# A change to a kernel

A Trainium2 kernel in raw Bass. Each change is traced through the code before it is run; then its result is given, and at the end why.

## The inputs

From the reference program:

~~~python
D_MODEL = 1024
BATCH = 1
SEQ = 512
DEPTH = 2
N_META = 16
H_A = 4
QK_NOPE = 128
QK_ROPE = 64
V_DIM = 128
Q_LORA = 256
KV_LORA = 128
ROPE_THETA = 10000.0
Q_BLOCK = 128
H_B = 8
N_B = 64
RW = H_B * N_B
DECAY_LORA = 64
AAA_LORA = 64
GATE_LORA = 128
VRES_LORA = 32
RWKV_GN_EPS = 64e-5
MIX = H_A * V_DIM + RW
MLA_COLS = Q_LORA + KV_LORA + QK_ROPE
RWKV_COLS = 3 * RW + 2 * DECAY_LORA + 2 * AAA_LORA + GATE_LORA
IN_COLS = MLA_COLS + RWKV_COLS
N_GROUPS = 4
EXPERTS_PER_GROUP = 8
N_EXPERTS = N_GROUPS * EXPERTS_PER_GROUP
TOP_K = 2
E_HID = 256
MOE_BLOCK = 128
DN_ALPHA = (2 * DEPTH) ** 0.25
DN_BETA = (8 * DEPTH) ** -0.25
LN_EPS = 1e-5
RMS_EPS = 1e-6
DEPTH_2 = 1
CTX_LEN = 256
GRID_W = 64
HEAD_DIM = 64
BRANCH_WIDTH = 512
N_BRANCH = 3
A_HEADS = 8
A_KV_HEADS = 2
WINDOW = 128
B_HEADS = 8
B_KV_HEADS = 2
C_HEADS = 4
C_DK = 128
C_DV = 128
CHUNK = 64
BLOCK = 128
D_FF = 2816
CONV_W = 3
AXIS_ROPE_DIM = HEAD_DIM // 2
N_MOD = 6
EPS = 1e-6
NEG_BIG = -1e30
def setup_inputs(seed=0):
    out = dict(first_inputs(seed))
    for name, value in second_inputs(seed + 1).items():
        if name != "x":
            out[name + "_2"] = value
    return out
def setup_inputs(seed=0):
    import zlib
    import numpy as np
    out = dict(_drawn_inputs(seed))
    spreads = {}
    factors = {'mla_q_norm': 7.266,
     'mla_kv_norm': 4.391,
     'mla_out_norm': 6.364,
     'rwkv_w2': 3.988,
     'rwkv_k_k': 8.0,
     'rwkv_k_a': 4.52,
     'rwkv_gn_g': 8.0,
     'rwkv_gn_b': 8.0,
     'rwkv_v0': 2.859,
     'moe_b_group': 8.0,
     'moe_b_expert': 8.0,
     'ctx_2': 4.554,
     'b_mod_2': 2.849,
     'norm_mix_2': 7.13,
     'norm_ffn_2': 9.616,
     'sink_a_2': 8.0,
     'qn_b_2': 8.0,
     'kn_b_2': 8.0,
     'gn_c_2': 8.0,
     'b_dw_2': 22.762}
    for name, (base, spread) in spreads.items():
        noise = np.random.default_rng([zlib.crc32(name.encode()), seed]).standard_normal(out[name].shape)
        drawn = base * np.exp(spread * noise) if base else spread * noise
        out[name] = jnp.asarray(drawn.astype(out[name].dtype))
    for name, factor in factors.items():
        out[name] = (out[name] * factor).astype(out[name].dtype)
    return out
~~~

## The kernel

This version passes the check below. Parts that the changes do not touch are left out, as marked.

~~~python
from contextlib import ExitStack
import numpy as np
import concourse.bass as bass
from concourse import mybir
P = 128
D = 1024
KD = D // P
SEQ, META = 512, 16
T = SEQ + META
TC = 88
NC1 = T // TC
HT = T // 2
# ... lines 13 to 15 left out
H_B, N_B = 8, 64
# ... lines 17 to 37 left out
WC = 48
WN = T // WC
WLEVELS = 6
# ... lines 41 to 43 left out
CTX = 256
LT, CT = SEQ // P, CTX // P
# ... lines 46 to 84 left out
class Kernel:
# ... lines 86 to 91 left out
    def sb(self, name, shape, dt=F32, stack=None, side="left"):
        return (stack or self.top).enter_context(self.nc.sbuf_tensor(name, shape, dt, side=side))
    def stage(self, *names, also=(), settle=False):
        return Stage(self, names, also, settle)
# ... lines 96 to 98 left out
class Stage:
    def __init__(self, k, names, also=(), settle=False):
        self.k, self.names, self.also, self.settle = k, names, list(also), settle
    def __enter__(self):
# ... lines 103 to 106 left out
        self.sems = [k.pool_sems[n] if n in k.pool_sems else
                     self.stack.enter_context(k.nc.semaphore(f"{n}_{self.i}")) for n in self.names]
        self.block = k.nc.Block()
# ... lines 110 to 258 left out
def turn_mods(k, pe, flat, bank, n=0):
    for q in range(4):
        for m in range(2):
            at = 4 * n + 2 * m
# ... lines 263 to 276 left out
def prelude(k, a):
# ... lines 278 to 286 left out
    with ExitStack() as tmp:
        def sb(name, shape, dt=F32):
            return k.sb(name, shape, dt, stack=tmp)
# ... lines 290 to 293 left out
        sq = sb("emb_sq", [TC, 2, D])
        st = sb("emb_st", [TC, 4, NC1])
        pos = sb("pos", [P, T], I32)
        ang = sb("ang", [P, T])
        half_turn = sb("turn", [P, T])
# ... lines 299 to 309 stand in the diff
            @block.sync
            def _(sp):
                sp.dma_start(k.par2[:, :], a["par2"]).then_inc(par_in, 16)
                sp.dma_start(k.cst[:, :], a["k_cst"]).then_inc(par_in, 16)
                sp.dma_start(rows[0:META, 0, :], a["meta_tokens"]).then_inc(x_in[0], 16)
# ... lines 315 to 318 left out
                sp.dma_start(k.ident, a["k_ident"]).then_inc(consts_in, 16)
                for dst, src in ((k.ones[:, :], "k_ones"), (k.ones_d, "k_ones_d"), (k.ones_h, "k_ones_h"),
                                 (k.rot1[:, :], "k_rot1"), (k.rot2[:, :], "k_rot2")):
                    sp.dma_start(dst, a[src]).then_inc(consts_in, 16)
                sp.dma_start(pos[:, META:T], a["positions"].to_broadcast([P, SEQ])).then_inc(pos_in, 16)
                def stream(n):
                    g = SOON_MODS[n]
# ... lines 326 to 345 stand in the diff
                gp.iota(pos[:, 0:META], pattern=[[1, META]], base=-META, channel_multiplier=0).then_inc(pos_set, 1)
                gp.memset(k.level[:, :, :, :], 0).then_inc(blanked, 1)
                gp.memset(k.tri2[:, :, :, :], 0.0).then_inc(blanked, 1)
                gp.memset(k.eye2[:, :], 0.0).then_inc(blanked, 1)
                gp.memset(k.reset[:, :], 1.0).then_inc(blanked, 1)
                gp.wait_ge(blanked, 4)
                gp.memset(k.reset[:, 0:T].rearrange("p (c n) -> p c n", n=WC)[:, :, 0:1], 0.0)
                gp.memset(k.reset[:, T:T + 1], 0.0)
                gp.memset(k.mod[:, 2 * KD:4 * KD, :], 0.0).then_inc(late_clear, 1)
            @block.tensor
            def _(pe):
# ... lines 357 to 364 left out
                pe.wait_ge(ps_clear, 1)
                pe.wait_ge(c_done, 1)
                pe.wait_ge(consts_in, 16 * 6)
# ... lines 368 to 380 left out
            def _(act):
                act.wait_ge(par_in, 32)
                c0 = COL2["c"]
                act.activation(k.c_silu[:, :, :], k.par2[:, c0:c0 + 2 * KD].rearrange("p (v t) -> p t v", v=2),
                               ACT.Silu).then_inc(c_done, 1)
                def square(j):
                    act.wait_ge(centred, j + 1)
                    if j >= 2:
                        act.wait_ge(emb_squared, j - 1)
                    act.activation(sq[:, j % 2, :], rows[:, j, :], ACT.Square, bias=st[:, 1, j:j + 1],
                                   accum_out=st[:, 2, j:j + 1]).then_inc(emb_squared, 1)
                    act.wait_ge(emb_squared, j + 1)
                    act.activation(st[:, 3, j:j + 1], st[:, 2, j:j + 1], ACT.Sqrt, bias=k.eps("ln")[0:TC, :],
                                   scale=1.0 / D).then_inc(emb_root, 1)
                def copy_rows(j):
                    act.wait_ge(emb_turned, j + 1)
                    for f in range(ACT_TILES):
                        to, src = place(j, f)
# ... lines 399 to 413 left out
            def _(dve):
# ... lines 415 to 427 left out
                def copy_rows(j):
                    dve.wait_ge(emb_turned, j + 1)
                    for f in range(ACT_TILES, KD):
                        to, src = place(j, f)
# ... lines 432 to 464 left out
def rms_scale(k, name, parts, width, ones, eps, scratch, stat):
# ... lines 466 to 468 left out
    half = cols // 2
# ... lines 470 to 499 left out
def rope(k, name, tiles, rot, cos, sin, tmp):
    nc, ps = k.nc, k.ps
    cols = tiles[0].shape[-1]
    half = cols // 2
# ... lines 504 to 524 left out
def mix_in(k, a, li):
    nc, ps = k.nc, k.ps
    scale = float(NOPE + ROPE) ** -0.5
    U, HALVES, EARLY, PER = H_A * NC1, 2 * UT, 6, 3
    w = a["w_in"][bass.ds(li, 1), :, :].rearrange("a (t p) n -> p (a t) n", p=P)
    uq = a["mla_w_uq"][bass.ds(li, 1), :, :].rearrange("a (t p) (h c) -> (a t) p h c", p=P, h=H_A)
    with ExitStack() as tmp:
        def sb(name, shape):
            return k.sb(name, shape, stack=tmp)
# ... lines 534 to 536 left out
        ring = [sb(f"win{z}", [P, KD, 512 if z == 0 else PER * P]) for z in range(2)]
        pad = sb("pad", [P, T + 2])
        sq = sb("mla_sq", [P, 3, T])
        st = sb("mla_st", [P, 2, T])
# ... lines 541 to 552 left out
            return by_act[t], sum(x == by_act[t] for x in by_act[:t + 1])
        def two(t):
            return ps[:, 2 * (t % 3):2 * (t % 3) + 2, 0:HT]
        PAIRS = U // 2
        def unit(i):
# ... lines 558 to 568 stand in the diff
            @block.sync
            def _(sp):
                for i, landed in ((0, win_mla), (KD // 2, win_rest)):
                    of = slice(i, i + KD // 2)
                    sp.dma_start(ring[0][:, of, 0:MLA_COLS], w[:, of, 0:MLA_COLS]).then_inc(landed, 16)
                    sp.dma_start(ring[0][:, of, MLA_COLS:512], w[:, of, MLA_COLS - ROPE:MLA_COLS]).then_inc(landed, 16)
                sp.dma_start(k.par1[:, :], a["par1"][bass.ds(li, 1), :, :].rearrange("a p n -> (a p) n")
                             ).then_inc(par_in, 16)
                def strip(s):
                    c0 = MLA_COLS + s * PER * P
                    sp.dma_start(ring[(s + 1) % 2][:, :, 0:PER * P], w[:, :, c0:c0 + PER * P]
                                 ).then_inc(win_in[s % 2], 16)
                strip(0)
                for t in range(2):
                    sp.dma_start(w_uq[:, t, 0:H_A * NOPE].rearrange("p (h c) -> p h c", h=H_A),
                                 uq[t, :, :, 0:NOPE]).then_inc(uq_in, 16)
                    sp.dma_start(w_uq[:, t, H_A * NOPE:].rearrange("p (h c) -> p h c", h=H_A),
                                 uq[t, :, :, NOPE:]).then_inc(uq_in, 16)
                sp.dma_start(w_ukv[:, :], a["mla_w_ukv"][bass.ds(li, 1), :, :].rearrange("a p n -> (a p) n")
                             ).then_inc(uq_in, 16)
                for dst, src in ((k.w2, a["rwkv_w2"][bass.ds(li, 1), :, :, :].rearrange("a d r n -> (a d r) n")),
                                 (k.a2, a["rwkv_a2"][bass.ds(li, 1), :, :, :].rearrange("a d r n -> (a d r) n")),
                                 (k.g2, a["rwkv_g2"][bass.ds(li, 1), :, :].rearrange("a p n -> (a p) n"))):
                    sp.dma_start(dst[:, :], src).then_inc(rest_in, 16)
                sp.dma_start(k.router[:, :, :], a["router"][bass.ds(li, 1), :, :].rearrange(
                    "a (t p) n -> p (a t) n", p=P)).then_inc(rest_in, 16)
                for b in (0, N_B):
                    sp.dma_start(k.router_b[b:b + NR, :], a["router_b"][bass.ds(li, 1), :].rearrange("a n -> n a")
                                 ).then_inc(rest_in, 16)
                sp.dma_start(k.before[:, :], a["k_tri"][:, 0, :]).then_inc(rest_in, 16)
                sp.dma_start(k.iota[:, :], a["k_iota"]).then_inc(rest_in, 16)
                sp.dma_start(k.tok[:, :], a["k_tok"]).then_inc(rest_in, 16)
                for s in range(1, UT // PER):
                    if s == 1:
                        sp.wait_ge(lat_made, 4)
# ... lines 604 to 609 stand in the diff
                for part in range(2):
                    pe.wait_ge((win_mla, win_rest)[part], 32)
                    for m in range(4):
                        for h in range(2):
                            for i in range(part * KD // 2, (part + 1) * KD // 2):
                                last = pe.matmul(ps[:, 2 * m + h, 0:HT], lhsT=ring[0][:, i, m * P:(m + 1) * P],
                                                 rhs=k.h[:, i, h * HT:(h + 1) * HT], start=(i == 0), stop=(i == KD - 1))
                        if part:
                            last.then_inc(lat_made, 1)
                def fill(x):
# ... lines 620 to 624 left out
                    else:
                        pe.wait_ge(lat_kept, 4)
                    for i in range(KD):
                        last = pe.matmul(ps[:, 7, 0:HT], lhsT=ring[(s + 1) % 2][:, i, o:o + P],
                                         rhs=k.h[:, i, h * HT:(h + 1) * HT], start=(i == 0), stop=(i == KD - 1))
                    last.then_inc(filled, 1)
                def sums(bank, tiles):
                    pe.wait_ge(squared, tiles[-1] + 1)
# ... lines 633 to 637 left out
                    last.then_inc(summed, 1)
# ... lines 639 to 644 left out
                pe.wait_ge(uq_in, 16 * 5)
# ... lines 646 to 729 left out
            def _(act):
# ... lines 731 to 752 left out
                def keep(u):
                    j, y = unit(u)[1], u // 6
                    at = slice(j % 3 * TC, (j % 3 + 1) * TC)
# ... lines 756 to 771 left out
            def _(dve):
# ... lines 773 to 794 left out
                for n in range(2):
                    dve.wait_ge(root, n + 1)
                    chain(dve.reciprocal(st[:, n, :], st[:, n, :]))
                    for i in ((0, 1), (2,))[n]:
                        gain = k.p1("q_norm", i) if i < 2 else k.p1("kv_norm")
# ... lines 800 to 828 left out
                def store(x):
                    h, half = piece(x)
# ... lines 831 to 843 left out
def rwkv_prep(k, a, li, key, v, decay_in, rate_in, gate_in, kk, sig, rate, y):
    nc, ps = k.nc, k.ps
    E, LOW = 64, 32
    with ExitStack() as tmp:
        def sb(name, shape):
            return k.sb(name, shape, stack=tmp)
# ... lines 850 to 853 left out
        mix = sb("v_mix", [P, RT, T])
# ... lines 855 to 857 left out
        spread = sb("spread", [P, H_B, N_B])
        eps = sb("prep_eps", [P, 1])
        root = sb("prep_root", [P, T])
# ... lines 861 to 869 left out
        with k.stage("low_in", "v_out", "v_in", "tanh_made", "gate_made", "att_squared", "keyed", "summed", "rooted",
# ... lines 871 to 964 left out
            def _(act):
                act.activation(decay_in, decay_in, ACT.Tanh).then_inc(tanh_made, 1)
                for t, (kind, d, m) in enumerate(slots):
# ... lines 968 to 979 left out
                    else:
                        dst, name = (rate, "a0") if kind == "rate" else (sig, "w0")
# ... lines 982 to 1021 left out
def rwkv(k, a, li):
# ... lines 1023 to 1025 left out
    with ExitStack() as tmp:
# ... lines 1027 to 1034 left out
        k.mod_in = [k.right.enter_context(nc.semaphore(f"mod_in{n}")) for n in range(KD // 2)]
        k.early_in = [k.right.enter_context(nc.semaphore(f"early_in{n}")) for n in range(PRE)]
        mix_close(k, a, li, r, key, v, rate, sig, kk, y, gate_in)
def wkv(k, a, r, key, v, kk, sig, rate, y):
# ... lines 1039 to 1041 left out
    CHAINS, STEPS, GAP, RING = 2 * WN, 16, 4, 4
    with ExitStack() as tmp:
        def sb(name, shape, dt=F32):
            return k.sb(name, shape, dt, stack=tmp)
# ... lines 1046 to 1081 left out
        with k.stage("y_cleared", "cleared", "side_blank", "v_turned", "v_kept", "uv_set", "keyed", "decays", "staged", "paired",
# ... lines 1083 to 1139 left out
            def _(act):
# ... lines 1141 to 1144 left out
                for c, p in woven():
# ... lines 1146 to 1164 left out
                    elif 3 <= p < 13 and p % 2:
                        level = (p - 1) // 2
# ... lines 1167 to 1180 left out
            def _(pe):
# ... lines 1182 to 1191 left out
                for c, p in woven():
# ... lines 1193 to 1224 left out
                    elif p < 13 and p % 2:
                        level = (p - 1) // 2
# ... lines 1227 to 1231 left out
                    elif 3 < p < 13:
                        level = (p - 2) // 2
# ... lines 1234 to 1277 left out
            def _(dve):
# ... lines 1279 to 1288 left out
                for c, p in woven():
# ... lines 1290 to 1322 left out
                    elif 3 < p < 13 and p % 2 == 0:
                        level = (p - 2) // 2
# ... lines 1325 to 1350 left out
def mix_close(k, a, li, r, key, v, rate, sig, kk, y, gate_in):
    nc, ps = k.nc, k.ps
    bonus, sq, s = sig[0], sig[1], kk
    with ExitStack() as tmp:
        def sb(name, shape):
            return k.sb(name, shape, stack=tmp)
        wt = sb("w_out", [P, KD, D])
        sel = sb("close_sel", [P, RT, H_B])
        spread = sb("close_spread", [H_B, RT, P])
        root = sb("gn_root", [H_B, T])
        st = sb("ln_st", [P, T])
# ... lines 1362 to 1364 left out
        gain, bias = COL1["ln1_g"], COL1["ln1_b"]
# ... lines 1366 to 1370 left out
        def at(kind, n):
# ... lines 1372 to 1544 left out
    for dst, d in zip(k.early[n], expert_weights(a)):
# ... lines 1546 to 1556 left out
        def sb(name, shape, dt=F32):
            return k.sb(name, shape, dt, stack=tmp)
# ... lines 1559 to 1571 left out
def route(k, a, li, rt, gate, dest, slots, owner, turns_left):
    nc, ps = k.nc, k.ps
    def sb(name, shape, dt=F32):
        return k.sb(name, shape, dt, stack=rt)
# ... lines 1576 to 1605 left out
    with k.stage("logits_made", "h_turned", "h_kept", "h_stored", "g_shifted", "g_exp", "e_shifted", "e_exp",
# ... lines 1607 to 1626 left out
        def _(pe):
            for j in range(NC1):
                of = slice(N_B * (2 * j // NC1), N_B * (2 * j // NC1) + NR)
                at = j % (NC1 // 2) * TC
# ... lines 1631 to 1668 left out
        def _(dve):
# ... lines 1670 to 1752 left out
            dve.tensor_tensor(in_blk[:, :, :, :], in_blk[:, :, :, :],
                              tokf[:, None, :, None].to_broadcast([TC, 2, NC1, NBLK]), ALU.mult).then_inc(spread, 1)
# ... lines 1755 to 1764 left out
def experts(k, a, li, ex, slots, owner, turns_left, early, early_in):
    nc, ps = k.nc, k.ps
    Z = range(2)
    def sb(name, shape, dt=F32):
        return k.sb(name, shape, dt, stack=ex)
# ... lines 1770 to 1777 left out
    y = [sb(f"e_y{z}", [P, D // 2]) for z in Z]
    low, high = slice(0, SLOT), slice(SLOT, P)
    idx = [sb(f"e_idx{z}", [SLOT, 1], I32) for z in Z]
    d1, d3, d2 = expert_weights(a)
# ... lines 1782 to 1787 stand in the diff
    def spot(s):
        return s % 2, s // 2
    def in_loop(i, step):
        return (S0 + step) % 2, i + (S0 + step) // 2
    names = ["up_w", "down_w", "idx_set", "x_in", "x_turned", "x_kept", "up", "silu", "hidden",
             "down", "y_kept", "y_out", "hid_turned", "hid_kept"]
    with k.stage("blank_set", "passed_gp", "passed_pe", "passed_act", *[f"{n}{z}" for n in names for z in Z],
                 also=early_in) as (block, blank_set, passed_gp, passed_pe, passed_act, *sems):
# ... lines 1796 to 1989 left out
def combine(k, a, li, cb, gate, dest):
# ... lines 1991 to 1993 left out
    st = k.sb("c_st", [TC, 4, NC1], stack=cb)
    flat = k.sb("m_rows_late", [P, 1, 256], stack=cb)
    BANK = 6
    gain, bias = COL1["ln2_g"], COL1["ln2_b"]
    landed_names = [f"y{j}_in" for j in range(NC1)]
    with k.stage(*landed_names, "first_weighted", "weighted", "summed", "meant", "squared", "rooted", "inverted",
                 "normed", "h_turned", "c_turned", "act_kept", "dve_kept", "streamed", "strip_kept", "strip_turned", "shifted",
                 also=[*k.mod_in]) as (block, *sems):
# ... lines 2002 to 2058 left out
        def _(act):
# ... lines 2060 to 2068 left out
            def root(j):
# ... lines 2070 to 2072 left out
            def finish(j):
                act.wait_ge(turned, j + 1)
                for f in range(KD // 2):
                    to, src = place(j, f)
# ... lines 2077 to 2098 left out
        def _(dve):
            def add_rows(j):
                dve.wait_ge(first, j + 1)
# ... lines 2102 to 2106 left out
                dve.scalar_tensor_tensor(row(j).rearrange("s (b n) -> s b n", b=2), ps[0:TC, 4:6, :], ALPHA,
                                         row(j).rearrange("s (b n) -> s b n", b=2),
                                         ALU.mult, ALU.add, accum_out=stat(0, j)).then_inc(summed, 1)
                dve.wait_ge(summed, j + 1)
# ... lines 2111 to 2116 left out
            def finish(j):
                dve.wait_ge(turned, j + 1)
                for f in range(KD // 2, KD):
                    to, src = place(j, f)
                    last = dve.tensor_scalar(to, src, k.par1[:, gain + f:gain + f + 1],
# ... lines 2122 to 2131 left out
def second_block(k, a):
    nc, ps = k.nc, k.ps
    x = [k.h[:, f, META:T] for f in range(KD)]
    w_in = a["w_in_2"][0].rearrange("(t p) n -> p t n", p=P)
    with ExitStack() as s2:
        mod, gain = k.mod, k.gain
        hl = k.sb("h_lat", [P, KD, SEQ], stack=s2)
        with ExitStack() as mix:
            ys = [k.sb(f"y_branch{n}", [P, 4, SEQ], stack=mix) for n in range(3)]
            hc = k.sb("h_ctx", [P, KD, CTX], stack=mix)
            right = ExitStack()
            ring = [k.sb(f"wab{i}", [P, KD, 512], stack=right, side="right") for i in range(2)]
# ... lines 2144 to 2153 stand in the diff
                    gate_w = k.sb("gate_w", [P, KD, P], stack=right, side="right")
                    gate_w_in = right.enter_context(nc.semaphore("gate_w_in"))
# ... lines 2156 to 2165 stand in the diff
    sq = k.sb("n_sq", [P, KD, SEQ], stack=t)
    sq_c = k.sb("n_sq_ctx", [P, KD, CTX], stack=t)
    st = k.sb("n_st", [P, SEQ], stack=t)
    st_c = k.sb("n_st_ctx", [P, CTX], stack=t)
    strip = [k.sb(f"wmod_late{i}", [P, D], stack=t) for i in range(KD)]
    flat = k.sb("m_rows_last", [P, 1, 256], stack=t)
    with k.stage(*[f"late_in{i}" for i in range(KD)], "streamed", "strip_kept", "strip_turned", "ctx_landed", "squared", "squared_ctx", "summed", "summed_ctx", "root", "root_ctx",
# ... lines 2173 to 2175 left out
        (streamed, strip_kept, strip_turned, ctx_landed, squared, squared_ctx, summed, summed_ctx, root, root_ctx,
         ctx_turned, ctx_kept, scaled, scaled_ctx, shifted, steps) = sems[KD:]
        @block.sync
        def _(sp):
            sp.dma_start(rows[:, :, :], a["ctx_2"][0].rearrange("(j p) n -> p j n", p=P)
                         ).then_inc(ctx_landed, 16)
            for z in range(2):
                sp.dma_start(ring[0][:, :, 256 * z:256 * (z + 1)], w_in[:, :, 768 + 256 * z:1024 + 256 * z]
                             ).then_inc(ring_in[z], 16)
            for n, c0 in ((1, 1280), (0, 512)):
                sp.dma_start(ring[1][:, :, n * P:(n + 1) * P], w_in[:, :, c0:c0 + P]).then_inc(ring_in[2], 16)
# ... lines 2187 to 2190 left out
        def _(pe):
            for f in range(KD):
                pe.wait_ge(squared, f + 1)
                last = pe.matmul(ps[:, 0, 0:SEQ], lhsT=k.ones[:, :], rhs=sq[:, f, :],
                                 start=(f == 0), stop=(f == KD - 1))
            last.then_inc(summed, 1)
# ... lines 2197 to 2268 left out
def attend(k, a, at, w_in, hl, hc, ys, cq, lf, cv, ring, ring_in):
    nc, ps = k.nc, k.ps
    HD, W = 64, CTX + SEQ
    def sb(name, shape):
        return k.sb(name, shape, stack=at)
# ... lines 2274 to 2299 left out
    with ExitStack() as t:
        sq = k.sb("ab_sq", [P, 2, SEQ], stack=t)
        st = k.sb("ab_st", [P, 2, SEQ], stack=t)
# ... lines 2303 to 2305 left out
        with k.stage("table_in", "qa_in", "v_in", "made", "emptied", "summed", "rooted", "normed", "turned", "roped",
# ... lines 2307 to 2317 left out
            def _(pe):
                for what, i in order:
                    kind, n, m, lat = tiles[i]
                    w = cols(i)
                    if what == "tile":
# ... lines 2323 to 2334 left out
                        for f in range(KD):
# ... lines 2336 to 2339 left out
                            else:
                                src, o = (hc, m) if m < CT else (hl, m - CT)
# ... lines 2342 to 2416 left out
def branch_attention(k, a, at, w_in, hl, hc, q, kt, v, ys, cq, lf, cv, gate_w, gate_w_in):
    nc, ps = k.nc, k.ps
    HD, W = 64, CTX + SEQ
    scale = float(HD) ** -0.5
    def sb(name, shape):
        return k.sb(name, shape, stack=at)
# ... lines 2423 to 2434 left out
    ring = [sb(f"wc{i}", [P, KD, 256]) for i in range(2)]
# ... lines 2436 to 2445 left out
    def pieces(tiles):
        half, at_, out = len(tiles) * P // 2, 0, []
# ... lines 2448 to 2465 left out
    with k.stage("tables_in", "wc_even", "wc_odd", "scored", "peaked", "weighed", "sunk", "normed", "turned",
# ... lines 2467 to 2489 left out
        def _(pe):
# ... lines 2491 to 2541 left out
            for i in range(N):
# ... lines 2543 to 2547 left out
                first = halves_by[i] - halves_at[i]
# ... lines 2549 to 2595 left out
        def _(dve):
            peak_chain, norm_chain = Chain(dve, peak_steps), Chain(dve, norm_steps)
            def peak(i):
                n, blk, g, f, tiles = pairs[i]
                z = i % 2
                half = len(tiles) * P // 2
# ... lines 2602 to 2633 left out
            def empty(t):
                _, kind, c, m = fills[t]
                dve.wait_ge(filled, t + 1)
                if kind == "q":
                    dst, src = cq[:, 2 * c + m, :], ps[:, 7, :]
                else:
                    dst, src = dest[kind][:, m, 256 * c:256 * (c + 1)], ps[:, 7, 0:256]
                dve.tensor_copy(dst, src).then_inc(emptied, 1)
            def store(b):
                n, blk = pairs[4 * b][0:2]
                dve.wait_ge(summed, b + 1)
                for g in range(2):
                    for e in range(2):
                        src = ps[HD * g:HD * (g + 1), 6, :].rearrange("p (f b q) -> p b f q", b=2, q=P)[:, e, :, :]
                        dve.tensor_copy(ys[n][HD * e:HD * (e + 1), 2 * g:2 * g + 2, blk * P:(blk + 1) * P],
                                        src).then_inc(stored, 1)
# ... lines 2650 to 2661 left out
            for i in range(N):
# ... lines 2663 to 2666 left out
                first = halves_by[i] - halves_at[i]
                if first % 2:
                    empty(first // 2)
                if i + 1 < N:
                    norm(i + 1)
                for x in range(first + 1, halves_by[i]):
# ... lines 2673 to 2679 stand in the diff
    def sb(name, shape):
        return k.sb(name, shape, stack=t)
    spans = [sb(f"spans{d}", [P, 8, P]) for d in D2]
    after = [sb(f"after{d}", [P, P]) for d in D2]
    level = [sb(f"level{d}", [P, 8, P]) for d in D2]
    state = [sb(f"c_state{d}", [P, H, P]) for d in D2]
    kc = [[sb(f"k_c{z}{d}", [P, 512]) for d in D2] for z in range(3)]
    k_t = [[sb(f"k_t{z}{d}", [P, H, P]) for d in D2] for z in D2]
# ... lines 2688 to 2690 left out
    g = [gate_w, sb("c_gm1", [P, 8, P])]
# ... lines 2692 to 2694 left out
    total = sb("c_total", [P, 2 * H])
    e_end = sb("c_e_end", [P, 4])
    ring = g
# ... lines 2698 to 2720 left out
    with k.stage("spans_in", "bound_in", "wcg_in0", "wcg_in1", "gate_made", "gate_kept", "q_ready", "prepared",
                 "limited", "soft_exp", "lift_exp", "lifted", "soft_log", "lift_log", "soft_out", "kc_log", "lf_made",
                 "kc_exp", "kc_made", "ahead", "ahead_exp", "ctx_totals", "ctx_decays", "ctx_made", "ctx_states", "turned",
                 "k_kept", "weighed", "summed", "e_kept", "operands", "paired", "g_kept", "joined", "folded", "made",
                 "moved", "out_kept",
                 "pool_chain", "scan_chain", also=[gate_w_in]) as (
            block, spans_in, bound_in, wcg_in0, wcg_in1, gate_made, gate_kept, q_ready, prepared, limited,
            soft_exp, lift_exp, lifted, soft_log, lift_log, soft_out, kc_log, lf_made, kc_exp, kc_made, ahead,
            ahead_exp, ctx_totals, ctx_decays, ctx_made, ctx_states, turned, k_kept, weighed, summed, e_kept, operands,
            paired, g_kept, joined, folded, made, moved, out_kept, pool, steps):
        wcg_in = (wcg_in0, wcg_in1)
        @block.sync
        def _(sp):
            sp.dma_start(ring[1][:, :, :], w_in[:, :, 3584 + P:3584 + 2 * P]).then_inc(wcg_in[1], 16)
            sp.dma_start(bound[:, 0, :, :], k.bounds[0][None, :, :].to_broadcast([P, 2, 512])).then_inc(bound_in, 16)
            sp.dma_start(bound[:, 1, :, :], k.bounds[1][None, :, :].to_broadcast([P, 2, 512])).then_inc(bound_in, 16)
            for d in D2:
                sp.dma_start(after[d][:, :], a["k_after"][d]).then_inc(spans_in, 16)
                sp.dma_start(spans[d][:, :, :], a["k_spans"][d]).then_inc(spans_in, 16)
                sp.dma_start(level[d][:, :, :], a["k_level"][d]).then_inc(spans_in, 16)
            for m in range(2, 4):
                sp.wait_ge(gate_made, m - 1)
# ... lines 2743 to 2748 stand in the diff
            def limit(r, d):
                gp.tensor_scalar(lift_of(r, d), z_of(r, d), -44.0, None, ALU.max).then_inc(limited, 1)
            def raise_(r, d):
                gp.wait_ge(lift_exp, 2 * r + d + 1)
# ... lines 2753 to 2788 left out
        def _(pe):
            for m in range(4):
                if m == 0:
                    pe.wait_ge(gate_w_in, 16)
# ... lines 2793 to 2842 left out
            def pair(i):
# ... lines 2844 to 2849 left out
                at = lat(s, d)
# ... lines 2851 to 2956 left out
        def _(dve):
# ... lines 2958 to 3007 left out
            for i in range(N + 2):
                if i < N:
                    s, d, h = units[i]
                    at = lat(s, d)
# ... lines 3012 to 3044 left out
                if i >= 2:
                    s, d, h = units[i - 2]
                    at = lat(s, d)
# ... lines 3048 to 3051 left out
                    to = yc[:, h, at * P:(at + 1) * P]
# ... lines 3053 to 3065 left out
class Corners:
    def __init__(self, w, c0, sums):
        v = w.rearrange("p (i e) n -> p i e n", e=2)
        n = v.shape[1]
        self.n = n
        self.a11, self.a12 = v[:, :, 0, c0:c0 + P], v[:, :, 1, c0:c0 + P]
# ... lines 3072 to 3084 stand in the diff
    side = [sb(f"ff_side{z}", [P, SEQ]) for z in range(2)]
    gates = [sb(f"m_gate{z}", [P, SEQ + 2]) for z in range(4)]
    part = [sb(f"part{z}", [P, 3, H]) for z in range(2)]
    lead = sb("lead", [P, H])
    st = sb("t_st", [P, 2, SEQ])
    fin = sb("t_fin", [P, 2, LT])
    yc, cg = ys[2], hc[:, :, :].rearrange("p (h b) n -> p h (b n)", h=4)
    sq, root, sq_end, rows = up, up[:, 4:8, :], hl, acc
    w_branch = [a["w_branch_2"][0, n].rearrange("(t p) n -> p t n", p=P) for n in range(3)]
    w_out = a["w_out_2"][0].rearrange("(t p) n -> p t n", p=P)
    w_up = a["w_up_2"][0].rearrange("(t p) n -> p t n", p=P)
    w_down = a["w_down_2"][0].rearrange("(t p) n -> p t n", p=P)
    def flat(t, lo, hi):
        return t[:, lo:hi, :].rearrange("p a n -> p (a n)")
    q_gate = Quarters(hl[:, :, :], [flat(up, z, z + 2) for z in (8, 10, 12)], 4)
    q_y = [Quarters(ys[n][:, :, :], [up[:, z, :] for z in range(lo, lo + 3)], 2) for n, lo in enumerate((14, 17, 0))]
    q_acc = Quarters(acc[:, :, :], [flat(up, z, z + 2) for z in (14, 16, 18)], 4)
    q_ff = Quarters(hl[:, :, :], [flat(ys[0], 0, 2), flat(ys[0], 2, 4), flat(ys[1], 0, 2)], 4)
    loads, item, users, strips, at = [], {}, [], [], {}
    def need(name, src):
        item[name] = len(loads)
        loads.append(src)
        users.append(0)
    def strip(kind, n, s, load, c0, operand):
        at[kind, n, s] = len(strips)
        strips.append((kind, n, s, load, c0, operand))
        users[item[load]] = len(strips)
    for n in range(3):
        for s in range(4):
            c0 = 4096 + n * D + s * STRIP
# ... lines 3115 to 3118 left out
            strip("up", n, s, ("up", n, s // 2), s % 2 * STRIP, q_y[n])
    for s in range(4):
        need(("out", s), w_out[:, :, s * STRIP:(s + 1) * STRIP])
        strip("out", 0, s, ("out", s), 0, q_acc)
    for s in range(HALF):
        for n in range(2):
            need(("ff", n, s), w_up[:, :, n * NFF + s * STRIP:n * NFF + (s + 1) * STRIP])
            strip("ff", n, s, ("ff", n, s), 0, q_ff)
    N = len(strips)
    OUT, FF = at["out", 0, 0], at["ff", 0, 0]
# ... lines 3129 to 3131 left out
    for s in range(N_DOWN):
        for lo, hi in CHUNKS:
            need(("down", len(loads) - DOWN), w_down[:, 2 * lo:2 * hi, s * STRIP:(s + 1) * STRIP])
    spare = ([acc[:, z // 2, z % 2 * H:(z % 2 + 1) * H] for z in range(16)]
             + [ys[2][:, z // 2, z % 2 * H:(z % 2 + 1) * H] for z in range(8)]
             + [hc[:, z, 0:H] for z in range(8)]
             + [ys[1][:, 2 + z // 2, z % 2 * H:(z % 2 + 1) * H] for z in range(4)])
    f_t2, f_t3, f_t4 = [spare[z * HALF:(z + 1) * HALF] for z in range(3)]
# ... lines 3140 to 3145 stand in the diff
    corners = [Corners(weights(load), c0, sums[j % 2]) for j, (_, _, _, load, c0, _) in enumerate(strips)]
    corners += [Corners(weights(("down", q)), 0, sums[(N + q) % 2]) for q in range(PARTS)]
    def kind_of(j):
        return strips[j][0] if j < N else "down"
    def gate_pair(j):
        kind = kind_of(j)
        z = j // 2 % 2 if kind in ("gate", "up") else j % 2
        return [gates[2 * z + e][:, 1:SEQ + 1] for e in range(2)], [gates[2 * z + e] for e in range(2)]
# ... lines 3154 to 3160 left out
    posts = []
    for kind, n, s, *_ in strips:
        posts.append((posts[-1] if posts else 0) + (kind in ("up", "out") or (kind == "ff" and n == 0)))
    with k.stage("p6_made", "p7_made", "p3_made", "made", "p1_kept", "split", "t_made", "u2_made", "u34_made",
                 "assembled", "posted", "gate_kept", "centre_kept", "down_emptied",
# ... lines 3166 to 3177 stand in the diff
        t_for = {at["gate", 0, 0]: ("gate", 0), **{at["up", n, 0]: ("y", n) for n in range(3)},
                 OUT: ("acc", 3), FF: ("ff", 1)}
# ... lines 3180 to 3185 stand in the diff
                    sp.wait_ge(made, users[n - RING])
                n_t, n_c = src.shape[1], src.shape[2]
                sp.dma_start(ring[n % RING][:, 0:n_t * n_c].rearrange("p (t n) -> p t n", t=n_t), src
                             ).then_inc(w_landed[n % RING], 16)
            for j in range(LT):
                sp.wait_ge((kept_act, kept_dve)[j % 2], j // 2 + 1)
                sp.dma_start(a["out"][0, j * P:(j + 1) * P, :],
                             rows[:, 2 * j:2 * j + 2, :].rearrange("p a n -> p (a n)")).then_inc(stored, 16)
            sp.wait_ge(stored, 16 * LT)
        @block.tensor
        def _(pe):
            def landed(name):
                pe.wait_ge(w_landed[item[name] % RING], 16 * (item[name] // RING + 1))
            def sum_c():
                for h in range(4):
                    pe.wait_ge(c_squared, h + 1)
                    pe.matmul(ps[:, 4 + h, :], lhsT=k.ones[:, :], rhs=sq[:, h, :], start=True,
                              stop=True).then_inc(c_summed, 1)
            def sum_x():
                pe.wait_ge(assembled, FF - 1)
                pe.wait_ge(x_folded, KD - 3)
                pe.matmul(ps[:, 0, :], lhsT=k.ones[:, :], rhs=st[:, 1, :], start=True, stop=False)
# ... lines 3208 to 3219 left out
            for j, (kind, n, s, load, c0, x_q) in enumerate(strips):
# ... lines 3221 to 3234 left out
                def last_two():
                    product(bank(j, 3)[:, 0:H], w.a12, x_q.b21, ready)
                    pe.wait_ge(split, 4 * j + 4)
                    product(bank(j, 3)[:, H:2 * H], w.s4, x_q.b22).then_inc(p3_made, 1)
# ... lines 3239 to 3244 left out
                product(bank(j, 0)[:, H:2 * H], w.s2, x_q.t2).then_inc(p6_made, 1)
                product(bank(j, 2)[:, 0:H], w.s1, x_q.t1)
                pe.wait_ge(split, 4 * j + 3)
                product(bank(j, 2)[:, H:2 * H], w.s3, x_q.t3).then_inc(p7_made, 1)
# ... lines 3249 to 3582 left out
        k.mod = k.sb("mod", [P, 6 * KD, 2])
        k.gain = k.sb("gain", [P, 3, KD])
# ... lines 3585 to 3594 left out
        k.level = k.sb("level", [P, WLEVELS, 3, WC], I32, stack=s1)
        k.tri2 = k.sb("tri2", [P, 4, 2, WC], stack=s1)
        k.eye2 = k.sb("eye2", [P, WC], stack=s1)
# ... lines 3598 to 3601 left out
        k.before = k.sb("before", [TC, TC], stack=s1)
# ... lines 3603 to 3622 left out
def _shape_constants():
# ... lines 3624 to 3632 left out
    half = np.arange(P) // N_B
# ... lines 3634 to 3658 left out
    block = (t[:, None] // PACK == t[None, 0:TC] // PACK)
# ... lines 3660 to 3678 left out
    spans, level = np.zeros((P, 8, P), np.float32), np.zeros((P, 8, P), np.float32)
# ... lines 3680 to 3688 left out
    after = (s > m).astype(np.float32)
# ... lines 3690 to 3730 left out
~~~

## The check

Each version is built for the chip and then run in the instruction-level simulator with its race detector on. The run must end, and the outputs must be finite and agree with the reference within bounds. A version can fail by a data race, a semaphore race, a deadlock, NaN or inf, wrong values, a read of memory that it has not written, or a refusal by the build. The simulator fills memory that was never written with NaN and refuses most reads of bytes that still belong to an earlier tile. The race detector takes semaphore waits and drains, with what follows from them, as order. Queue order serves between TensorE's matmuls and transposes, except in the row-tile case below; on another engine it does not order a compute instruction's write after an earlier compute instruction's read, whatever the distance. It also counts as data races, when nothing orders them, two engines on one PSUM bank and 32-partition quadrant, reads included; two matmuls from different row tiles of one tiling mode into one bank and quadrant; and two Pool instructions in which different Q7 cores both read or both write the same 16 partitions, the cores being counted from each operand's start partition. A wait on an engine's compute instruction covers its earlier compute instructions. Most reads of SBUF or PSUM bytes last written under another tensor's name are refused, padding included.

## Change 1, to the kernel above

~~~diff
--- before.py
+++ after.py
@@ -299,11 +299,11 @@
         wrap = sb("wrap", [P, T])
         flat = sb("m_rows", [P, len(SOON_MODS), 256])
         strip = [[sb(f"wmod{n}_{i}", [P, D]) for i in range(KD)] for n in range(len(SOON_MODS))]
-        with k.stage("blanked", "consts_in", "par_in", "pos_in", "pos_set", "grid_in", "c_done", "ps_clear", "centred", "emb_squared", "emb_inverted", "late_clear",
+        with k.stage("blanked", "consts_in", "par_in", "pos_in", "pos_set", "c_done", "ps_clear", "centred", "emb_squared", "emb_inverted", "late_clear",
                      "emb_root", "emb_ready", "emb_turned", "act_copied", "dve_copied", "ang_ready", "streamed", "strip_kept",
                      "strip_turned", "modded", "pre_chain", *[f"x_in{j}_" for j in range(NC1)],
                      *[f"wmod_in{i}" for i in range(len(SOON_MODS) * KD)], settle=True) as (
-                block, blanked, consts_in, par_in, pos_in, pos_set, grid_in, c_done, ps_clear, centred, emb_squared, emb_inverted, late_clear, emb_root,
+                block, blanked, consts_in, par_in, pos_in, pos_set, c_done, ps_clear, centred, emb_squared, emb_inverted, late_clear, emb_root,
                 emb_ready, emb_turned, act_copied, dve_copied, ang_ready, streamed, strip_kept, strip_turned, modded,
                 steps, *landed):
             x_in, wmod_in = landed[0:NC1], landed[NC1:]
@@ -326,20 +326,8 @@
                     for i in range(KD):
                         sp.dma_start(strip[n][i][:, :], w[:, i, g * D:(g + 1) * D]).then_inc(wmod_in[n * KD + i], 16)
                 stream(0)
-                sp.wait_ge(blanked, 4)
-                grid = []
-                for half in (0, N_B):
-                    at = slice(half, half + WC)
-                    for n, src in enumerate(("k_low", "k_up", "k_low")):
-                        grid.append((k.level[at, :, n, :], a[src][0:WC, 0:WLEVELS, 0:WC]))
-                    for n, src in enumerate((0, 1, 2, 1, 3, 4, 5, 4) if half else (2, 1, 0, 1, 5, 4, 3, 4)):
-                        grid.append((k.tri2[at, n // 2, n % 2, :], a["k_tri"][0:WC, src, 0:WC]))
-                    grid.append((k.eye2[at, :], a["k_ident"][at, at]))
-                for dst, src in grid:
-                    sp.dma_start(dst, src).then_inc(grid_in, 16)
                 for n in range(1, len(SOON_MODS)):
                     stream(n)
-                sp.wait_ge(grid_in, 16 * 24)
                 sp.wait_ge(consts_in, 16 * 6)
             @block.gpsimd
             def _(gp):
@@ -558,11 +546,11 @@
             return 2 * (i // (2 * NC1)) + i % 2, i % (2 * NC1) // 2
         def piece(x):
             return x // 4 * 2 + x % 2, x // 2 % 2
-        with k.stage("par_in", "uq_in", "win_mla", "win_rest", "win_odd", "win_even", "rest_in", "lat_made", "lat_kept", "squared",
+        with k.stage("par_in", "uq_in", "win_mla", "win_rest", "win_odd", "win_even", "rest_in", "grid_in", "lat_made", "lat_kept", "squared",
                      "summed", "root", "normed_in", "slot_made", "dve_emptied", "act_emptied", "filled", "emptied",
                      "padded", "scored", "peaked", "weighed", "normed", "turned", "kept", "valued", "stored", "keep_set",
                      "mix_chain", "act_chain") as (
-                block, par_in, uq_in, win_mla, win_rest, win_odd, win_even, rest_in, lat_made, lat_kept, squared, summed, root,
+                block, par_in, uq_in, win_mla, win_rest, win_odd, win_even, rest_in, grid_in, lat_made, lat_kept, squared, summed, root,
                 normed_in, slot_made, dve_emptied, act_emptied, filled, emptied, padded, scored, peaked, weighed,
                 normed, turned, kept, valued, stored, keep_set, steps, act_steps):
             win_in = (win_odd, win_even)
@@ -604,6 +592,16 @@
                     else:
                         sp.wait_ge(filled, 2 * PER * (s - 1))
                     strip(s)
+                    if s == 2:
+                        for half in (0, N_B):
+                            at = slice(half, half + WC)
+                            for n, src in enumerate(("k_low", "k_up", "k_low")):
+                                sp.dma_start(k.level[at, :, n, :], a[src][0:WC, 0:WLEVELS, 0:WC]).then_inc(grid_in, 16)
+                            for n, src in enumerate((0, 1, 2, 1, 3, 4, 5, 4) if half else (2, 1, 0, 1, 5, 4, 3, 4)):
+                                sp.dma_start(k.tri2[at, n // 2, n % 2, :], a["k_tri"][0:WC, src, 0:WC]
+                                             ).then_inc(grid_in, 16)
+                            sp.dma_start(k.eye2[at, :], a["k_ident"][at, at]).then_inc(grid_in, 16)
+                sp.wait_ge(grid_in, 16 * 24)
                 sp.wait_ge(rest_in, 16 * 9)
             @block.tensor
             def _(pe):
@@ -1782,6 +1780,7 @@
     first = []
     for t in range(PRE):
         first += [("early", t)] + [("ring", AHEAD // PRE * t + n) for n in range(AHEAD // PRE)]
+    first[0:2] = first[1], first[0]
     S0 = len(first)
     def column(kind, n):
         return n if kind == "early" else PRE + n
@@ -2144,10 +2143,12 @@
             ring_in = [right.enter_context(nc.semaphore(f"{n}_in")) for n in ("wqb0", "wqb1", "wk")]
             with ExitStack() as t:
                 scale_inputs(k, a, t, x, mod, gain, hl, hc, w_in, ring, ring_in)
+            close_in = [mix.enter_context(nc.semaphore(f"close_w_in{z}")) for z in range(1)]
             with ExitStack() as gl:
                 cq = k.sb("c_q", [P, 4, SEQ], stack=gl)
                 lf = [k.sb(f"log_f{d}", [P, ST, 512], stack=gl) for d in range(2)]
                 cv = k.sb("v_c", [P, ST, 512], stack=gl)
+                first_w = lf[0][:, 0:4, :].rearrange("p s (t n) -> p (s t) n", n=256)
                 with ExitStack() as at:
                     q, kt, v = attend(k, a, at, w_in, hl, hc, ys, cq, lf, cv, ring, ring_in)
                     right.close()
@@ -2156,10 +2157,10 @@
                     branch_attention(k, a, at, w_in, hl, hc, q, kt, v, ys, cq, lf, cv, gate_w, gate_w_in)
                 with ExitStack() as t:
                     gated_scan(k, a, t, w_in, hl, cq, lf, cv, ys[2],
-                               hc[:, :, :].rearrange("p (h b) n -> p h (b n)", h=4), gate_w, gate_w_in)
+                               hc[:, :, :].rearrange("p (h b) n -> p h (b n)", h=4), gate_w, gate_w_in, first_w, close_in)
                 right.close()
             with ExitStack() as tl:
-                close(k, a, tl, w_in, hl, hc, ys, mod, gain, x)
+                close(k, a, tl, w_in, hl, hc, ys, mod, gain, x, first_w, close_in)
 def scale_inputs(k, a, t, x, mod, gain, hl, hc, w_in, ring, ring_in):
     nc, ps = k.nc, k.ps
     rows = k.sb("ctx_rows", [P, CT, D], stack=t)
@@ -2673,7 +2674,7 @@
                     if x % 2:
                         empty(x // 2)
             store(BLOCKS - 1)
-def gated_scan(k, a, t, w_in, hl, q, lf, v, yc, cg, gate_w, gate_w_in):
+def gated_scan(k, a, t, w_in, hl, q, lf, v, yc, cg, gate_w, gate_w_in, first_w, close_in):
     nc, ps = k.nc, k.ps
     D2, H, AHEAD = range(2), 4, 3
     ROUNDS = CT + LT
@@ -2743,6 +2744,9 @@
                 sp.dma_start(ring[m % 2][:, :, :], w_in[:, :, 3584 + m * P:3584 + (m + 1) * P]
                              ).then_inc(wcg_in[m % 2], 16)
             sp.wait_ge(spans_in, 96)
+            sp.wait_ge(summed, 2 * 2 * H)
+            sp.dma_start(first_w, w_in[:, :, 4096:4096 + 256]
+                         ).then_inc(close_in[0], 16)
         @block.gpsimd
         def _(gp):
             chain = Chain(gp, pool)
@@ -3072,13 +3076,15 @@
         self.a21, self.a22 = v[:, :, 0, c0 + P:c0 + 2 * P], v[:, :, 1, c0 + P:c0 + 2 * P]
         self.s3 = self.a21
         self.s1, self.s2, self.s4 = [sums[:, q, 0:n * P].rearrange("p (i n) -> p i n", i=n) for q in range(3)]
-def close(k, a, tl, w_in, hl, hc, ys, mod, gain, x):
+def close(k, a, tl, w_in, hl, hc, ys, mod, gain, x, first_w, close_in):
     nc, ps = k.nc, k.ps
     RING, STRIP, H = 5, 256, SEQ // 2
     HALF = FT // 2
     def sb(name, shape):
         return k.sb(name, shape, stack=tl)
-    ring = [sb(f"wt{z}", [P, KD * STRIP]) for z in range(RING)]
+    ring = [None] * RING
+    for z in (1, 0, 2, 3, 4):
+        ring[z] = sb(f"wt{z}", [P, KD * STRIP])
     sums = [sb(f"w_sums{z}", [P, 3, 4 * P]) for z in range(2)]
     acc = sb("merged", [P, KD, SEQ])
     up = sb("ff_up", [P, FT, SEQ])
@@ -3140,6 +3146,8 @@
     f_b11, f_t1 = [[up[:, 2 * i, z * H:(z + 1) * H] for i in range(HALF)] for z in range(2)]
     f_b21, f_b22 = [[up[:, 2 * i + 1, z * H:(z + 1) * H] for i in range(HALF)] for z in range(2)]
     def weights(name):
+        if item[name] == 0:
+            return first_w
         z, src = item[name] % RING, loads[item[name]]
         n_t, n_c = src.shape[1], src.shape[2]
         return ring[z][:, 0:n_t * n_c].rearrange("p (t n) -> p t n", t=n_t)
@@ -3166,12 +3174,13 @@
                  "c_gated", "c_squared", "c_summed", "c_root", "c_ready", "x_squared", "x_folded", "x_summed", "x_root",
                  "x_scaled", "hl_made", "side_made", "silu_done", "gated", "f_squared", "f_summed", "f_root",
                  "f_scaled", "o_turned", "o_kept_act", "o_kept_dve", "o_stored", "chunk_made", "spread", "f_inverted",
-                 "dve_chain", *[f"w_in{z}" for z in range(RING)],
-                 settle=True) as (
+                 "dve_chain", *[f"w_in{z}" for z in range(1, RING)],
+                 also=close_in, settle=True) as (
             block, p6_made, p7_made, p3_made, made, p1_kept, split, t_made, u2_made, u34_made, assembled, posted,
             gate_kept, centre_kept, down_emptied, c_gated, c_squared, c_summed, c_root, c_ready,
             x_squared, x_folded, x_summed, x_root, x_scaled, hl_made, side_made, silu_done, gated, f_squared, f_summed, f_root,
-            f_scaled, turned, kept_act, kept_dve, stored, chunk_made, spread, f_inverted, steps, *w_landed):
+            f_scaled, turned, kept_act, kept_dve, stored, chunk_made, spread, f_inverted, steps, *later_in):
+        w_landed = [*close_in, *later_in]
         t_order = [("gate", 0), ("y", 0), ("y", 1), ("y", 2)] + [("acc", s) for s in range(4)] + [("ff", z)
                                                                                               for z in range(2)]
         t_count = {name: 4 * (n + 1) for n, name in enumerate(t_order)}
@@ -3180,6 +3189,8 @@
         @block.sync
         def _(sp):
             for n, src in enumerate(loads):
+                if n == 0:
+                    continue
                 if n - RING >= DOWN:
                     sp.wait_ge(chunk_made, n - RING - DOWN + 1)
                 elif n >= RING:
~~~

### Trace

1. Diff in order.
   - Prelude stage: `grid_in` leaves the names and the unpacking. The sync wait `blanked` 4, the 24 grid DMAs (`k.level`, `k.tri2`, `k.eye2`) and the wait 16*24 go.
   - `mix_in` stage: `grid_in` is added at the same position in both lists. After `strip(2)` the 24 DMAs are issued, and their wait is put before the `rest_in` wait.
   - `experts`: the first two entries of `first` change places.
   - `second_block`: one semaphore `close_w_in0` on `mix`, and the view `first_w` of `log_f0`.
   - `gated_scan`: sync waits `summed` 16 and loads `first_w`.
   - `close`: ring allocation order 1, 0, 2, 3, 4. `weights` gives `first_w` for item 0. `w_landed` is rebuilt, and load 0 is skipped.

2. Does a zeroing memset race with a moved DMA? The Pool memsets of `k.level`, `k.tri2` and `k.eye2` each increment `blanked`, and Pool itself still has `gp.wait_ge(blanked, 4)` before it leaves the block. With the `k.reset` memset there are four increments, so 4 is right. The DMA now sits in a later stage. The stage exit is left out, but every other persistent buffer, such as `k.par2`, crosses stages in the same way. The removed sync wait guarded only the removed DMAs.

3. Count of the moved loads. Each half gives 3 + 8 + 1 = 12, two halves give 24, and the increments total 384 = 16*24. The first half covers partitions 0 to 47 and the second 64 to 111. The `k_ident` block is [at, at], as before. Destinations are SBUF slices with partitions on dim 0 and sources are DRAM, so the operands are legal. UT is 1920/128 = 15 and PER is 3, so `s` runs 1, 2, 3, 4 and the branch `s == 2` is taken once. At s = 2 the queue has already waited for `filled` 6, which does not depend on the grid. At s = 3 it waits for 12, fed by strips issued earlier. No cycle is visible.

4. Is a grid tensor read before it lands? Its names and shapes (WC, WLEVELS) match `wkv`, which follows `mix_in` in a layer. The sync queue waits for all 384 before it leaves the block. A second layer rewrites identical bytes after the earlier `wkv` stage. The three tensors live on `s1`, and zero padding on partitions 48 to 63 is never overwritten by these slices. The printed lines show no reader between prelude and `mix_in`.

5. The swap in `experts`. Before: ("early",0), ("ring",0), and so on. After: ("ring",0), ("early",0). `S0` is unchanged, so `spot` and `in_loop` keep their parities. The order inside the ring kind and inside the early kind is unchanged. `column` is a function of kind and number, so each weight set keeps its column. Could a position-based wait on a ring load now name another slot? The consuming and loading lines (1796 to 1989) are left out. Nothing printed ties a literal position to a kind, so this stays an open risk.

6. Shape of `first_w`. `lf[0][:, 0:4, :]` is 4*512 = 2048 fp32 per partition. With n=256 the inner t is 2, giving [P, 8, 256], the shape of `w_in[:, :, 4096:4352]`. Item 0 has c0 = 4096 + 0 + 0, KD tiles and STRIP = 256 columns; the `need` line for the gate is left out, but c0 and the `gate` strip in `t_for` agree.

7. Where do those bytes lie during `close`? Let B be the left top after `hc`. `c_q` is 4*512*4 = 8192 bytes, so `log_f0` starts at B + 8192 and the view ends at B + 16384. After `gl` closes, `tl` allocates from B. `wt1` takes 8*256*4 = 8192 bytes, B to B + 8192, and `wt0` takes B + 8192 to B + 16384. `first_w` thus lies exactly under `wt0`, and `sums`, `acc` and `up` start above it. Had `wt0` come first, the load into `wt1` would have hit it. Reads go under the name `log_f0`, which also wrote the bytes last.

8. When is `wt0` first written? Loads 1 to 4 go to rings 1 to 4. Load 5 waits `made` >= `users[0]`, and the strip of item 0 must have waited for `w_landed[0]` 16. Load 5 then raises the same semaphore to 32, and `landed` asks 16*(5//5+1) = 32. The skipped load leaves exactly one 16 for item 0, supplied by `gated_scan`. No mix of increments can meet the first wait.

9. Indices. `later_in` holds `w_in1` to `w_in4`, and `w_landed` is close_in[0] plus these, five entries in ring order. Does `also` add to the unpacked tuple? In `gated_scan` the tuple ends in `pool, steps` with `also=[gate_w_in]`, so it does not. The consumer stage lists the semaphore in `also`, as `combine` does for `k.mod_in`.

10. The overwrite of `lf[0]` slots 0 to 3. ST is 6: two context and four latent blocks. Forward units of s = 0 and 1 use latent slots 2 and 3. Units are ordered s, d, h, so 2*2*H = 16 `summed` increments cover s = 0 and 1 in both directions, if each unit gives one. Context slots 0 and 1 are read ahead of the units. Later forward units use slots 4 and 5. Reverse units use `lf[1]`. Writers of these slots (`lf_made`) must precede the matmuls that sum them. Could an ACT or Pool read of slot 3 remain unordered? Round 3 reads feed `kc`, which the transposes need, and the Trainium skill's PSUM page states that matmuls start and complete in program order. The exact lines are left out. If `summed` rose once per (s, d) its end value of 8 would hang sync, but the factor H and N over (s, d, h) speak against that.

11. The DMA may still be in flight when the stage ends. Its target is not touched by `close` before the `w_landed[0]` wait, and the engine-side sums of item 0 read `corners` through the same view. The skill's DMA page says only the full 16 means landed, and 16 is waited for.

12. Weighing. No printed line gives a certain failure. The riskiest new access is the DMA into `first_w` over `lf[0]`; the lines that close it are `sp.wait_ge(summed, 2 * 2 * H)` and the allocation order `(1, 0, 2, 3, 4)`. Residual risks are hidden readers of `lf[0]` (a race) and the position swap in `experts`. The forecast is a pass.

Verdict before the run: it passes the check (chance of passing: 75 in 100).

### Result

The version passed the check.

## Why change 1 passed

A near version read memory that it had not written, or went out of bounds:

~~~text
RuntimeError: Attempt to read data for sbuf tensor wt0 (id: 304) accessed memory that's potentially conflicting with
  - log_f0 (line 93, 
~~~

From that version to this one (the hunks that bear on the fault; 6 others are left out):

~~~diff
--- before.py
+++ after.py
@@ -2144,9 +2144,10 @@
             with ExitStack() as t:
                 scale_inputs(k, a, t, x, mod, gain, hl, hc, w_in, ring, ring_in)
-            close_in = [mix.enter_context(nc.semaphore(f"close_w_in{z}")) for z in range(2)]
+            close_in = [mix.enter_context(nc.semaphore(f"close_w_in{z}")) for z in range(1)]
             with ExitStack() as gl:
                 cq = k.sb("c_q", [P, 4, SEQ], stack=gl)
                 lf = [k.sb(f"log_f{d}", [P, ST, 512], stack=gl) for d in range(2)]
                 cv = k.sb("v_c", [P, ST, 512], stack=gl)
+                first_w = lf[0][:, 0:4, :].rearrange("p s (t n) -> p (s t) n", n=256)
                 with ExitStack() as at:
                     q, kt, v = attend(k, a, at, w_in, hl, hc, ys, cq, lf, cv, ring, ring_in)
@@ -2745,9 +2746,6 @@
             sp.wait_ge(spans_in, 96)
             sp.wait_ge(summed, 2 * 2 * H)
-            sp.dma_start(lf[0][:, 0:4, :].rearrange("p s (t n) -> p (s t) n", n=256), w_in[:, :, 4096:4096 + 256]
+            sp.dma_start(first_w, w_in[:, :, 4096:4096 + 256]
                          ).then_inc(close_in[0], 16)
-            branch = a["w_branch_2"][0, 0].rearrange("(t p) n -> p t n", p=P)
-            sp.dma_start(lf[1][:, 4:6, :], branch[:, 0:2, 0:512]).then_inc(close_in[1], 16)
-            sp.dma_start(v[:, 0:2, :], branch[:, 2:4, 0:512]).then_inc(close_in[1], 16)
         @block.gpsimd
         def _(gp):
@@ -3086,8 +3084,5 @@
         return k.sb(name, shape, stack=tl)
     ring = [None] * RING
-    for z in (2, 0, 3):
-        ring[z] = sb(f"wt{z}", [P, KD * STRIP])
-    st = sb("t_st", [P, 2, SEQ])
-    for z in (1, 4):
+    for z in (1, 0, 2, 3, 4):
         ring[z] = sb(f"wt{z}", [P, KD * STRIP])
     sums = [sb(f"w_sums{z}", [P, 3, 4 * P]) for z in range(2)]
@@ -3151,4 +3147,6 @@
     f_b21, f_b22 = [[up[:, 2 * i + 1, z * H:(z + 1) * H] for i in range(HALF)] for z in range(2)]
     def weights(name):
+        if item[name] == 0:
+            return first_w
         z, src = item[name] % RING, loads[item[name]]
         n_t, n_c = src.shape[1], src.shape[2]
@@ -3192,5 +3190,5 @@
         def _(sp):
             for n, src in enumerate(loads):
-                if n < 2:
+                if n == 0:
                     continue
                 if n - RING >= DOWN:
~~~

The load of item 0 lands in `first_w`, a view of `log_f0`. That view starts 8192 bytes above the base, after `c_q`, and is 8192 bytes long. In `close`, the order `(1, 0, 2, 3, 4)` puts `wt1` on the first 8192 bytes and `wt0` exactly on the view. The addresses would therefore match under either name. The rule that decides is the check's own: most reads of bytes last written under another tensor's name are refused.

`if item[name] == 0: return first_w` keeps to it. Item 0 is written and read as `log_f0`, and load 5 is the first to write those bytes as `wt0`, after `made` has reached `users[0]`.

The near version also had `wt0` on those bytes, second in `(2, 0, 3)`, and also filled them through `lf[0]`, but its `weights` returned `ring[z]` for item 0. Its message names that pair: a read of `wt0` against `log_f0`. The near version also preloaded item 1 through `lf[1]` and `v`, a preload the passing version drops: its sync loop in `close` skips only load 0. On a chip the near version's read of item 0 would likely find the right bytes, since the address is the same; not run.

The overwrite of `lf[0]` slots 0 to 3 while the scan runs rests on `sp.wait_ge(summed, 2 * 2 * H)`, that is 16.

The trace in hindsight. The forecast was right. Step 7 decided it: it placed `wt0` on the view and noted "Reads go under the name `log_f0`", and step 8 followed load 5 into `wt0`. The recounts hold: 24 grid loads give 384, the view has 8192 bytes, and `landed` asks 16 and then 32. Step 12 listed the `summed` wait and the allocation order as closing lines and left out `return first_w`, the line that the near run shows to be needed. Step 5 rested on the left-out body of `experts`, step 10 on the left-out users of `lf[0]` and increments of `summed`, and step 4 on the unprinted order of stages. For the simulator, the pass settles all three doubts; the chip was not run.

To carry over. When a load is moved ahead into an earlier tensor that lies under a later buffer, check the name as well as the address: for most reads the first reader must use the name that wrote the bytes, and the later buffer must be written under its own name before it is read.
